# A change to a kernel

A Trainium2 kernel in raw Bass for eight cores. Each change is traced through the code before it is run; then its result is given, and at the end why.

## The inputs

From the reference program:

~~~python
D_MODEL = 1024
BATCH = 8
SEQ = 2048
DEPTH = 1
DEC_BATCH = 128
DEC_SEQ = 8
PAST_LEN = 16384
PAGE_SIZE = 128
MIX_WIDTH = D_MODEL
CONV_DIM = MIX_WIDTH // 2
CONV_GROUPS = 8
CONV_K = 3
HEADS_B = 8
HEAD_DIM_B = (MIX_WIDTH - CONV_DIM) // HEADS_B
CHUNK_DIM = HEADS_B * HEAD_DIM_B
CHUNK = 128
D_FF = ((8 * D_MODEL // 3 + 127) // 128) * 128
PLE_DIM = 256
IN_COLS = 3 * CONV_DIM + 2 * CHUNK_DIM
EPS = 1e-6
kernel_name = "hymba_conv_gmlp_macaron_step"
def setup_inputs(seed: int = 0) -> dict:
    key = jax.random.key(seed)
    ks = iter(jax.random.split(key, 40))
    f32 = jnp.float32
    def nrm(shape, scale):
        return jax.random.normal(next(ks), shape, f32) * scale
    def gain(shape):
        return 1.0 + 0.05 * jax.random.normal(next(ks), shape, f32)
    d = {}
    d["x_prompt"] = nrm((BATCH, SEQ, D_MODEL), 1.0)
    d["x_sample"] = nrm((DEC_BATCH, DEC_SEQ, D_MODEL), 1.0)
    d["p_prompt"] = nrm((DEPTH, BATCH, SEQ, PLE_DIM), 1.0)
    d["p_sample"] = nrm((DEPTH, DEC_BATCH, DEC_SEQ, PLE_DIM), 1.0)
    d["state_conv"] = nrm((DEPTH, DEC_BATCH, CONV_K - 1, CONV_DIM), 1.0)
    d["ffn1_pre_g"] = gain((DEPTH, D_MODEL))
    d["ffn1_post_g"] = gain((DEPTH, D_MODEL))
    d["ffn1_w_gate"] = nrm((DEPTH, D_MODEL, D_FF), D_MODEL ** -0.5)
    d["ffn1_w_up"] = nrm((DEPTH, D_MODEL, D_FF), D_MODEL ** -0.5)
    d["ffn1_w_down"] = nrm((DEPTH, D_FF, D_MODEL), D_FF ** -0.5)
    d["mix_pre_g"] = gain((DEPTH, D_MODEL))
    d["mix_post_g"] = gain((DEPTH, D_MODEL))
    d["w_in"] = nrm((DEPTH, D_MODEL, IN_COLS), D_MODEL ** -0.5)
    d["conv_w"] = nrm((DEPTH, CONV_K, CONV_DIM), CONV_K ** -0.5)
    d["v_norm_g"] = gain((DEPTH, HEADS_B, HEAD_DIM_B))
    d["w_s"] = nrm((DEPTH, HEADS_B, CHUNK, CHUNK), CHUNK ** -0.5)
    d["b_s"] = 1.0 + nrm((DEPTH, HEADS_B, CHUNK), 0.1)
    d["out_g_a"] = gain((DEPTH, CONV_DIM))
    d["out_g_b"] = gain((DEPTH, CHUNK_DIM))
    d["w_out"] = nrm((DEPTH, MIX_WIDTH, D_MODEL), MIX_WIDTH ** -0.5)
    d["ffn2_pre_g"] = gain((DEPTH, D_MODEL))
    d["ffn2_post_g"] = gain((DEPTH, D_MODEL))
    d["ffn2_w_gate"] = nrm((DEPTH, D_MODEL, D_FF), D_MODEL ** -0.5)
    d["ffn2_w_up"] = nrm((DEPTH, D_MODEL, D_FF), D_MODEL ** -0.5)
    d["ffn2_w_down"] = nrm((DEPTH, D_FF, D_MODEL), D_FF ** -0.5)
    d["ple_w_gate"] = nrm((DEPTH, D_MODEL, D_MODEL), D_MODEL ** -0.5)
    d["ple_w_proj"] = nrm((DEPTH, PLE_DIM, D_MODEL), PLE_DIM ** -0.5)
    d["ple_post_g"] = gain((DEPTH, D_MODEL))
    return d
~~~

## The kernel

This version passes the check below.

~~~python
import numpy as np
import concourse.bass as bass
import concourse.mybir as mybir
from concourse.bass_utils import run_bass_kernel_spmd
F32 = mybir.dt.float32
BF16 = mybir.dt.bfloat16
AF = mybir.ActivationFunctionType
ALU = mybir.AluOpType
AX = mybir.AxisListType
NCORES = 8
D = 1024
FF = 2816
NFF = 22
SEQ = 2048
NSAMP = 128
NTOK = SEQ + NSAMP
WMAX = 1152
PLE = 256
EPS = 1e-6
NSLOT = 8
SLOT_EL = 4096
NFILL = 44
BIGF = 13824
G1POST, GMPRE, GMPOST, G2PRE, G2POST, GPLE = range(6)
NGAIN = 6
CW, CGV, CGA, CGB, CG1 = 0, 12, 16, 20, 24
NGC = 32
_COLLECT = None
_USED = None
class Ev:
    __slots__ = ("sem", "val", "key", "idx")
    def __init__(self, sem, val, key, idx=None):
        self.sem, self.val, self.key, self.idx = sem, val, key, idx
def _flat(evs, out):
    for e in evs:
        if e is None:
            continue
        if isinstance(e, (list, tuple)):
            _flat(e, out)
        else:
            out.append(e)
    return out
class Eng:
    def __init__(self, nc, e, name):
        self.e, self.name = e, name
        self.sem = nc.alloc_semaphore("sem_" + name)
        self.n = 0
        self.idx = 0
        self.seen = {}
    def wait(self, *evs):
        best = {}
        for ev in _flat(evs, []):
            if ev.key not in best or best[ev.key].val < ev.val:
                best[ev.key] = ev
        for ev in best.values():
            if self.seen.get(ev.key, 0) >= ev.val:
                continue
            self.e.wait_ge(ev.sem, ev.val)
            self.seen[ev.key] = ev.val
            if _COLLECT is not None and ev.idx is not None:
                _COLLECT.add((ev.key, ev.idx))
    def mark(self, ins):
        self.idx += 1
        if _USED is not None and (self.name, self.idx) not in _USED:
            return Ev(self.sem, self.n, self.name, self.idx)
        self.n += 1
        ins.then_inc(self.sem, 1)
        return Ev(self.sem, self.n, self.name, self.idx)
class DmaSem:
    def __init__(self, nc, name):
        self.sem = nc.alloc_semaphore(name)
        self.name = name
        self.n = 0
    def add(self, ins):
        self.n += 16
        ins.then_inc(self.sem, 16)
        return Ev(self.sem, self.n, self.name)
class Bank:
    def __init__(self, ap):
        self.t = ap
        self.free = []
class Pass:
    def __init__(self, idx, rows, tiles, sample):
        self.idx, self.rows, self.tiles, self.sample = idx, rows, tiles, sample
        self.nb = len(rows)
    def blocks(self, ti):
        c0, w = self.tiles[ti]
        return list(range(c0 // 128, (c0 + w) // 128))
PASSES = [
    Pass(0, [128 * b for b in range(8)] + [SEQ], [(0, 384), (384, 384), (768, 384)], 8),
    Pass(1, [1024 + 128 * b for b in range(8)], [(0, 512), (512, 512)], None),
]
def build_program():
    nc = bass.Bass("TRN2", target_bir_lowering=False)
    def din(name, shape):
        return nc.dram_tensor(name, list(shape), F32, kind="ExternalInput").ap()
    def dout(name, shape):
        return nc.dram_tensor(name, list(shape), F32, kind="ExternalOutput").ap()
    x_d = din("x", [NTOK, D])
    xT_d = din("xT", [128, 8 * NTOK])
    pT_d = din("pT", [128, 2, NTOK])
    sc_d = din("sc", [128, 4, 32])
    gain_d = din("gain", [NGAIN, D])
    gcol_d = din("gcol", [128, NGC])
    gv_d = din("gv", [1, 512])
    w_d = din("w", [NFILL, 128, SLOT_EL])
    wsT_d = din("wsT", [128, 8, 128])
    wsS_d = din("wsS", [128, 8, 8])
    bs_d = din("bs", [2, 4, 128])
    y_d = dout("y", [NTOK, D])
    ncp_d = dout("ncp", [128, 8])
    ncs_d = dout("ncs", [128, 128])
    cvp_d = dout("cvp", [128, 512])
    cvs_d = dout("cvs", [128, 512])
    SP = Eng(nc, nc.sync, "sp")
    PE = Eng(nc, nc.tensor, "pe")
    ACT = Eng(nc, nc.scalar, "act")
    DVE = Eng(nc, nc.vector, "dve")
    POOL = Eng(nc, nc.gpsimd, "pool")
    h_t = nc.alloc_sbuf_tensor("h", [128, 9, D], F32)
    nT_t = nc.alloc_sbuf_tensor("nT", [128, 8, WMAX], BF16)
    big_t = nc.alloc_sbuf_tensor("big", [128, 2 * BIGF], BF16)
    ring_t = nc.alloc_sbuf_tensor("ring", [128, NSLOT, SLOT_EL], BF16)
    gain_t = nc.alloc_sbuf_tensor("gains", [128, 3, D], F32)
    zsc_t = nc.alloc_sbuf_tensor("zsc", [128, 2, D], F32)
    sg_t = nc.alloc_sbuf_tensor("sg", [128, 2, 512], F32)
    ident_t = nc.alloc_sbuf_tensor("ident", [128, 128], BF16)
    ones_t = nc.alloc_sbuf_tensor("ones", [128, 128], BF16)
    wmT_t = nc.alloc_sbuf_tensor("wmT", [128, 8, 128], BF16)
    wmTs_t = nc.alloc_sbuf_tensor("wmTs", [128, 8, 128], BF16)
    bbc_t = nc.alloc_sbuf_tensor("bbc", [128, 4, 128], F32)
    gc_t = nc.alloc_sbuf_tensor("gc", [128, NGC], F32)
    st_t = nc.alloc_sbuf_tensor("st", [128, 16, 4], F32)
    sv_t = nc.alloc_sbuf_tensor("sv", [128, 4, 3, 8], F32)
    carry_t = nc.alloc_sbuf_tensor("carry", [128, 4, 2], F32)
    sct_t = nc.alloc_sbuf_tensor("sct", [128, 4, 32], F32)
    ncv_t = nc.alloc_sbuf_tensor("ncv", [128, 4, 32], F32)
    bigf = big_t[:].bitcast(F32)
    hmid = big_t[:, 0:NFF * WMAX].rearrange("p (j s) -> p j s", j=NFF)
    ZR, YAB, MIXO = 0, 4608, 9216
    pT_v = bigf[:, 12672:12672 + 1152].bitcast(BF16).rearrange("p (k s) -> p k s", k=2)
    def nb(b, j0):
        return hmid[:, j0:j0 + 8, b * 128:(b + 1) * 128]
    def gb(b):
        i = b % 6
        return zsc_t[:, i - 4, :] if i >= 4 else bigf[:, 1024 * i:1024 * (i + 1)]
    ps = [nc.alloc_psum_tensor("ps%d" % i, [128, 1024], F32) for i in range(4)]
    banks = [Bank(ps[i // 2][:, 512 * (i % 2):512 * (i % 2) + 512]) for i in range(8)]
    rot = {"all": 0, "pair": 0, "tp": 0}
    def get_bank():
        b = banks[rot["all"] % 8]
        rot["all"] += 1
        assert b.free is not None
        PE.wait(b.free)
        b.free = None
        return b
    def get_tp():
        b = banks[6 + rot["tp"] % 2]
        rot["tp"] += 1
        assert b.free is not None
        PE.wait(b.free)
        b.free = None
        return b
    def get_pair():
        i = rot["pair"] % 3
        rot["pair"] += 1
        lo, hi = banks[2 * i], banks[2 * i + 1]
        assert lo.free is not None and hi.free is not None
        PE.wait(lo.free, hi.free)
        lo.free = hi.free = None
        return ps[i], lo, hi
    def mm_group(out_ap, pairs, wait=None, kwait=None):
        PE.wait(wait)
        n = len(pairs)
        ins = None
        for i, (l, r) in enumerate(pairs):
            if kwait is not None:
                PE.wait(kwait[i])
            ins = nc.tensor.matmul(out_ap, l, r, start=(i == 0), stop=(i == n - 1))
        return PE.mark(ins)
    def act(wait, **kw):
        ACT.wait(wait)
        return ACT.mark(nc.scalar.activation(**kw))
    def stt(wait, out, in0, scalar, in1, op0=ALU.mult, op1=ALU.mult):
        DVE.wait(wait)
        return DVE.mark(nc.vector.scalar_tensor_tensor(out=out, in0=in0, scalar=scalar, in1=in1, op0=op0, op1=op1))
    def tt(wait, out, in0, in1, op):
        DVE.wait(wait)
        return DVE.mark(nc.vector.tensor_tensor(out=out, in0=in0, in1=in1, op=op))
    def copy_v(wait, out, in_):
        DVE.wait(wait)
        return DVE.mark(nc.vector.tensor_copy(out, in_))
    slot_sem = [[DmaSem(nc, "slot%d_%d" % (i, hf)) for hf in range(2)] for i in range(NSLOT)]
    slot_rel = [None] * NSLOT
    fill_ev = {}
    wr = {"issued": 0, "used": 0, "limit": 2 * NFILL, "owed": 0}
    MAXFLY = 3
    FULL, HALF = SLOT_EL, SLOT_EL // 2
    FILL_W = [FULL] * 16 + [HALF] + [FULL] * 5 + [FULL] * 2 + [FULL] * 16 + [HALF] + [FULL] * 2 + [HALF]
    assert len(FILL_W) == NFILL
    def issue_next():
        f = wr["issued"]
        if f >= 2 * NFILL:
            return
        if f >= wr["limit"]:
            wr["owed"] += 1
            return
        s = f % NSLOT
        POOL.wait(slot_rel[s], fill_ev.get(f - MAXFLY))
        ev = []
        for o in range(0, FILL_W[f % NFILL], HALF):
            ev.append(slot_sem[s][o // HALF].add(
                nc.gpsimd.dma_start(out=ring_t[:, s, o:o + HALF], in_=w_d[f % NFILL, :, o:o + HALF])))
        fill_ev[f] = ev
        wr["issued"] += 1
    def pay_owed(wait):
        POOL.wait(wait)
        wr["limit"] = 2 * NFILL
        n, wr["owed"] = wr["owed"], 0
        for _ in range(n):
            issue_next()
    def release(f, ev):
        slot_rel[f % NSLOT] = ev
        issue_next()
    def next_fill():
        f = wr["used"]
        wr["used"] += 1
        return f, fill_ev[f]
    def slot(f, kw, n):
        return ring_t[:, f % NSLOT, 0:kw * n].rearrange("p (k n) -> p k n", k=kw)
    gain_sem = [DmaSem(nc, "gain%d" % i) for i in range(3)]
    gain_ev = {}
    def gain_load(i, wait=None):
        if i >= 2 * NGAIN:
            return
        SP.wait(wait)
        gain_ev[i] = gain_sem[i % 3].add(nc.sync.dma_start(
            out=gain_t[:, i % 3, :], in_=gain_d[i % NGAIN:i % NGAIN + 1, :].broadcast_to([128, D])))
    def gain(i):
        return gain_t[:, i % 3, :]
    st_n = {"i": 0}
    def rstd_of(src, junk, wait, n, c=1.0):
        e = st_n["i"] % 16
        st_n["i"] += 1
        s = st_t[:, e, :]
        e1 = act(wait, out=junk, in_=src, func=AF.Square, accum_out=s[:, 0:1])
        e2 = act([e1], out=s[:, 1:2], in_=s[:, 0:1], func=AF.Ln, bias=c * EPS, scale=c / n)
        e3 = act([e2], out=s[:, 2:3], in_=s[:, 1:2], func=AF.Exp, scale=-0.5)
        return s[:, 2:3], e3
    tq = []
    nT_ev = {}
    def queue_T(b, src, wait):
        tq.append((b, src, wait))
    def emit_T(bank_of, on_act=True):
        b, src, wait = tq.pop(0)
        bank = bank_of()
        o = bank.t.bitcast(BF16).rearrange("p (k s) -> p k s", k=8)
        PE.wait(wait, ev_ident)
        ins = None
        for k in range(8):
            ins = nc.tensor.transpose(o[:, k, :], src[:, k, :], ident_t[:])
        ev = PE.mark(ins)
        dst = nT_t[:, :, b * 128:(b + 1) * 128]
        if on_act:
            e = act([ev], out=dst, in_=o, func=AF.Copy)
        else:
            e = copy_v([ev], dst, o)
        bank.free = e
        nT_ev[b] = e
        return ev
    h_ev = {}
    def pre(b, gi, dst, junk_wait=None):
        r, e3 = rstd_of(h_t[:, b, :], dst, [h_ev[b], junk_wait], D)
        e = stt([e3, gain_ev[gi]], dst, h_t[:, b, :].rearrange("p (k s) -> p k s", k=8), r,
                gain(gi).rearrange("p (k s) -> p k s", k=8))
        return e
    pc = {"ev": None}
    def pchain(ins):
        pc["ev"] = POOL.mark(ins)
        POOL.wait(pc["ev"])
        return pc["ev"]
    CB = 10368
    wst_v = bigf[:, CB:CB + 1024].rearrange("p (h s) -> p h s", h=8)
    wss_v = bigf[:, CB + 1024:CB + 1088].rearrange("p (h s) -> p h s", h=8)
    mask_v = bigf[:, CB + 1088:CB + 1216]
    mbd_v = bigf[:, CB + 1216:CB + 1344]
    identf = bigf[:, CB + 1344:CB + 1472]
    h_sem = [DmaSem(nc, "h%d" % b) for b in range(9)]
    xt_sem = [DmaSem(nc, "xt%d" % i) for i in range(3)]
    hflat = h_t[:].rearrange("p b d -> p (b d)")
    XT = {(0, ti): hflat[:, 8 * c0:8 * (c0 + w)] for ti, (c0, w) in enumerate(PASSES[0].tiles)}
    XT[1, 0] = bigf[:, 8192:12288]
    XT[1, 1] = bigf[:, 4096:8192]
    xt_ev = {}
    def xt_load(P, ti, wait=None):
        c0, w = P.tiles[ti]
        SP.wait(wait)
        o = 8 * (c0 if P.idx == 0 else WMAX + c0)
        xt_ev[P.idx, ti] = xt_sem[ti].add(nc.sync.dma_start(out=XT[P.idx, ti], in_=xT_d[:, o:o + 8 * w]))
    def x_load(P, b, wait=None):
        SP.wait(wait)
        h_ev[b] = h_sem[b].add(nc.sync.dma_start(out=h_t[:, b, :], in_=x_d[P.rows[b]:P.rows[b] + 128, :]))
    c_sem = DmaSem(nc, "consts")
    gc_sem = DmaSem(nc, "gcol")
    xt_load(PASSES[0], 0)
    ev_gc = gc_sem.add(nc.sync.dma_start(out=gc_t[:], in_=gcol_d))
    ev_ones = pchain(nc.gpsimd.memset(ones_t[:], 1.0 / 512.0))
    pchain(nc.gpsimd.memset(identf, 0.0))
    ev_if = pchain(nc.gpsimd.affine_select(out=identf, in_=identf, compare_op=ALU.not_equal, fill=1.0, base=0,
                                           pattern=[[-1, 128]], channel_multiplier=1))
    pchain(nc.gpsimd.memset(mask_v, 1.0))
    pchain(nc.gpsimd.affine_select(out=mask_v, in_=mask_v, compare_op=ALU.is_ge, fill=0.0, base=0,
                                   pattern=[[1, 128]], channel_multiplier=-1))
    mbd3 = mbd_v.rearrange("p (q s) -> p q s", q=16)
    pchain(nc.gpsimd.memset(mbd_v, 1.0))
    pchain(nc.gpsimd.affine_select(out=mbd3, in_=mbd3, compare_op=ALU.is_ge, fill=0.0, base=0,
                                   pattern=[[-8, 16], [0, 8]], channel_multiplier=1))
    pchain(nc.gpsimd.affine_select(out=mbd3, in_=mbd3, compare_op=ALU.is_ge, fill=0.0, base=7,
                                   pattern=[[8, 16], [0, 8]], channel_multiplier=-1))
    pchain(nc.gpsimd.affine_select(out=mbd_v, in_=mbd_v, compare_op=ALU.is_ge, fill=0.0, base=0,
                                   pattern=[[1, 128]], channel_multiplier=-1))
    ev_pc = pchain(nc.gpsimd.memset(carry_t[:], 0.0))
    while wr["issued"] < NSLOT:
        issue_next()
    for ti in range(1, 3):
        xt_load(PASSES[0], ti, [fill_ev[ti - 1][0]])
    ev_ident = copy_v([ev_if], ident_t[:], identf)
    act([ev_ones], out=st_t[:, 0, 0:1], in_=ones_t[:, 0:1], func=AF.Ln)
    warm = banks[7]
    PE.wait(ev_ones)
    for _ in range(90):
        ins = nc.tensor.matmul(warm.t[:, 0:128], ones_t[:], ones_t[:], start=True, stop=True)
    warm.free = PE.mark(ins)
    const = {}
    def const_loads():
        c_sem.add(nc.sync.dma_start(out=wst_v, in_=wsT_d))
        c_sem.add(nc.sync.dma_start(out=wss_v, in_=wsS_d))
        c_sem.add(nc.sync.dma_start(out=sct_t[:], in_=sc_d))
        for hf in range(2):
            const["ev"] = c_sem.add(nc.sync.dma_start(out=bbc_t[64 * hf:64 * hf + 64, :, :],
                                                      in_=bs_d[hf:hf + 1, :, :].broadcast_to([64, 4, 128])))
    def late_consts():
        const["wm"] = tt([ev_pc, const["ev"]], wmT_t[:], wst_v, mask_v.unsqueeze(1).broadcast_to([128, 8, 128]),
                         ALU.mult)
        const["wms"] = tt([ev_pc, const["ev"]], wmTs_t[:].rearrange("p h (q t) -> p h q t", q=16),
                          wss_v.unsqueeze(2).broadcast_to([128, 8, 16, 8]),
                          mbd3.unsqueeze(1).broadcast_to([128, 8, 16, 8]), ALU.mult)
    def gcol(i):
        return gc_t[:, i:i + 1]
    sg_free = [None, None]
    sgc = {"i": 0}
    hm = {"ev": None}
    def gu_unit(P, f, fev, j0, ti, guard, hook=None):
        c0, w = P.tiles[ti]
        cols = slice(c0, c0 + w)
        evl = None
        for jj in range(2):
            j = j0 + jj
            sv = ring_t[:, f % NSLOT, 2048 * jj:2048 * jj + 2048]
            wg = sv[:, 0:1024].rearrange("p (k n) -> p k n", k=8)
            wu = sv[:, 1024:2048].rearrange("p (k n) -> p k n", k=8)
            kw = xn_ev.get((P.idx, ti))
            bg = get_bank()
            evg = mm_group(bg.t[:, 0:w], [(wg[:, k, :], nT_t[:, k, cols]) for k in range(8)],
                           wait=[fev[jj], [nT_ev[b] for b in P.blocks(ti)] if kw is None else None], kwait=kw)
            bu = get_bank()
            evl = mm_group(bu.t[:, 0:w], [(wu[:, k, :], nT_t[:, k, cols]) for k in range(8)])
            si = sgc["i"] % 2
            sgc["i"] += 1
            ev_s = act([evg, sg_free[si]], out=sg_t[:, si, 0:w], in_=bg.t[:, 0:w], func=AF.Silu)
            bg.free = ev_s
            hm["ev"] = tt([ev_s, evl, guard(j)], hmid[:, j, cols], bu.t[:, 0:w], sg_t[:, si, 0:w], ALU.mult)
            bu.free = hm["ev"]
            sg_free[si] = hm["ev"]
            if hook is not None and jj == hook[0]:
                hook[1]()
        return evl
    def gu_stage(P, heads, guard, hooks=None, order=None):
        hooks = hooks or {}
        hd = [next_fill() for _ in range(heads)]
        evl = None
        nt = len(P.tiles)
        for s, ti in order or [(s, ti) for ti in range(nt) for s in range(heads)]:
            f, fev = hd[s]
            while tq and any(b not in nT_ev for b in P.blocks(ti)):
                emit_T(get_bank)
            if s == heads - 1 and ti + 1 < nt:
                while tq and tq[0][0] in P.blocks(ti + 1):
                    emit_T(get_bank)
            evl = gu_unit(P, f, fev, 2 * s, ti, guard, hooks.get((s, ti)))
            if ti == nt - 1:
                release(f, evl)
        assert not tq
        for s in range(heads, NFF // 2):
            f, fev = next_fill()
            for ti in range(nt):
                evl = gu_unit(P, f, fev, 2 * s, ti, guard, hooks.get((s, ti)))
            release(f, evl)
    xn_ev = {}
    def x_square(P, ti, wait=None):
        c0, w = P.tiles[ti]
        X = XT[P.idx, ti].rearrange("p (k s) -> p k s", k=8)
        sq = []
        for i in range(0, 8, 2):
            o = nT_t[:, i:i + 2, c0:c0 + w]
            if (P.idx, ti) == (0, 0) and i % 4:
                sq.append(tt([xt_ev[P.idx, ti]], o, X[:, i:i + 2, :], X[:, i:i + 2, :], ALU.mult))
            else:
                sq.append(act([xt_ev[P.idx, ti], wait], out=o, in_=X[:, i:i + 2, :], func=AF.Square))
        return sq
    def x_stat(P, ti, sq, bank_of):
        c0, w = P.tiles[ti]
        bank = bank_of()
        PE.wait(ev_ones)
        ins = None
        for k in range(8):
            PE.wait(sq[k // 2])
            ins = nc.tensor.matmul(bank.t[:, 0:w], ones_t[:], nT_t[:, k, c0:c0 + w], start=(k == 0), stop=(k == 7))
        ev = PE.mark(ins)
        e1 = act([ev], out=bank.t[:, 0:w], in_=bank.t[:, 0:w], func=AF.Ln, bias=EPS, scale=0.5)
        return bank, act([e1], out=bank.t[:, 0:w], in_=bank.t[:, 0:w], func=AF.Exp, scale=-0.5)
    def x_apply(P, ti, bank, e2):
        c0, w = P.tiles[ti]
        X = XT[P.idx, ti].rearrange("p (k s) -> p k s", k=8)
        out = []
        for k in range(8):
            out.append(stt([e2, ev_gc], nT_t[:, k, c0:c0 + w], X[:, k, :], gcol(CG1 + k), bank.t[:, 0:w]))
        bank.free = out[-1]
        xn_ev[P.idx, ti] = out
        return out[-1]
    zfree = [None, None]
    def post_stat(b, pair, ev, c, j0):
        pt, lo, hi = pair
        return rstd_of(pt[:].rearrange("p (k s) -> p k s", k=8), nb(b, j0), [ev], D, c)
    def post_apply(b, pair, st, gi):
        pt, lo, hi = pair
        zi = b % 2
        r, e3 = st
        DVE.wait(h_ev[b])
        e = stt([e3, gain_ev[gi], zfree[zi]], zsc_t[:, zi, :], pt[:], r, gain(gi))
        lo.free = hi.free = e
        h_ev[b] = zfree[zi] = tt([e], h_t[:, b, :], h_t[:, b, :], zsc_t[:, zi, :], ALU.add)
        return e
    def proj_block(P, b, nk, lhs, per, fl, wait, release_as_used):
        pair = get_pair()
        pt, lo, hi = pair
        PE.wait(wait)
        ins = None
        if release_as_used:
            for k in range(nk):
                f, fev = fl[k // per]
                PE.wait(fev)
                sv = slot(f, per, 1024) if (k // per) * per + per <= nk else slot(f, nk - (k // per) * per, 1024)
                for o, half in ((lo, 0), (hi, 1)):
                    ins = nc.tensor.matmul(o.t, lhs(k), sv[:, k % per, half * 512:half * 512 + 512],
                                           start=(k == 0), stop=(k == nk - 1))
                if k % per == per - 1 or k == nk - 1:
                    ev = PE.mark(ins)
                    release(f, ev)
            return pair, ev
        for o, half in ((lo, 0), (hi, 1)):
            for k in range(nk):
                f, fev = fl[k // per]
                PE.wait(fev)
                sv = ring_t[:, f % NSLOT, (k % per) * 1024 + half * 512:(k % per) * 1024 + half * 512 + 512]
                ins = nc.tensor.matmul(o.t, lhs(k), sv, start=(k == 0), stop=(k == nk - 1))
        return pair, PE.mark(ins)
    def tok_stage(P, nk, nfl, lhs, wait, gpost, c, lag, j0, pre_fn, hooks=None):
        fl = [next_fill() for _ in range(nfl)]
        pend = None
        for b in range(P.nb):
            last = b == P.nb - 1
            pair, ev = proj_block(P, b, nk, lambda k, b=b: lhs(b, k), 4, fl, wait(b), last)
            if hooks and b in hooks:
                hooks[b]()
            st = post_stat(b, pair, ev, c, j0)
            while tq and tq[0][0] <= b - lag:
                emit_T(get_tp)
            e = post_apply(b, pair, st, gpost)
            if lag == 1:
                pre_fn(b, ev)
            else:
                if pend is not None:
                    pre_fn(*pend)
                pend = (b, ev)
        if pend is not None:
            pre_fn(*pend)
        return e
    vo_sem = DmaSem(nc, "vo")
    gv_sem = DmaSem(nc, "gv")
    o_sem = DmaSem(nc, "small")
    cnt = {"sq": 0, "v": 0, "vn": 0}
    carry = {"ev": ev_pc}
    def mixer(P):
        nt = len(P.tiles)
        wm = max(w for _, w in P.tiles)
        zt = [bigf[:, ZR + i * 4 * (wm + 2):ZR + (i + 1) * 4 * (wm + 2)].rearrange("p (c s) -> p c s", c=4)
              for i in range(2)]
        zs = bigf[:, ZR + 3088:ZR + 3728].rearrange("p (c q s) -> p c q s", c=4, q=16)
        yab = bigf[:, YAB:YAB + 4 * WMAX].rearrange("p (c s) -> p c s", c=4)
        mixo = bigf[:, MIXO:MIXO + 4 * WMAX].rearrange("p (c s) -> p c s", c=4)
        vn = [bigf[:, ZR + 256 * i:ZR + 256 * (i + 1)].bitcast(BF16) for i in range(8)]
        sq = [bigf[:, ZR + 2048 + 256 * i:ZR + 2304 + 256 * i].bitcast(BF16) for i in range(4)]
        gvb = bigf[:, ZR + 3072:ZR + 3584]
        vout = bigf[:, ZR + 3584:ZR + 4096]
        sqv = [sg_t[:, i, :] for i in range(2)]
        fC, evC = next_fill()
        fH, evH = next_fill()
        def proj(f, fev, ti, c):
            c0, w = P.tiles[ti]
            b = get_bank()
            sv = slot(f, 8, 512)
            ev = mm_group(b.t[:, 0:w], [(sv[:, k, c * 128:(c + 1) * 128], nT_t[:, k, c0:c0 + w]) for k in range(8)],
                          wait=[fev, [nT_ev[x] for x in P.blocks(ti)]])
            return b, ev
        def parts(ti):
            c0, w = P.tiles[ti]
            smp = P.sample is not None and P.sample in P.blocks(ti)
            return c0, w, (w - 128 if smp else w), smp
        conv_ev = {}
        ev_zi = None
        e_carry = carry["ev"]
        evl = None
        for ti in range(nt):
            c0, w, wp, smp = parts(ti)
            z = zt[ti % 2]
            if ti == 0:
                ev_zi = copy_v([e_carry, ev_pc], z[:, :, 0:2], carry_t[:])
            if smp:
                ev_zs = copy_v([const["ev"]], zs[:, :, :, 0:2], sct_t[:].rearrange("p c (q s) -> p c q s", q=16))
            ca = []
            for c in range(4):
                b, evl = proj(fC, evC, ti, c)
                e = act([evl, conv_ev.get(ti - 2)], out=z[:, c, 2:2 + wp], in_=b.t[:, 0:wp], func=AF.Copy)
                if smp:
                    e = act(None, out=zs[:, c, :, 2:10], in_=b.t[:, wp:w].rearrange("p (q s) -> p q s", q=16),
                            func=AF.Copy)
                b.free = e
                ca.append(e)
            if ti == nt - 1:
                release(fC, evl)
            zev = []
            for c in range(4):
                b, evl = proj(fH, evH, ti, c)
                e = tt([evl, ca[c]], z[:, c, 2:2 + wp], b.t[:, 0:wp], z[:, c, 2:2 + wp], ALU.mult)
                if smp:
                    zv = zs[:, c, :, 2:10]
                    e = tt(None, zv, b.t[:, wp:w].rearrange("p (q s) -> p q s", q=16), zv, ALU.mult)
                b.free = e
                zev.append(e)
            if ti == nt - 1:
                release(fH, evl)
            if ti == 0:
                while tq:
                    ev_T = emit_T(get_bank)
            if ti + 1 < nt:
                ev_zi2 = copy_v([zev[3], conv_ev.get(ti - 1)], zt[(ti + 1) % 2][:, :, 0:2], z[:, :, wp:wp + 2])
            else:
                e_carry = copy_v([zev[3]], carry_t[:], z[:, :, wp:wp + 2])
            ce = []
            for c in range(4):
                e = act([zev[c], ev_zi, ev_T], out=yab[:, c, c0:c0 + wp], in_=z[:, c, 2:2 + wp], func=AF.Copy,
                        scale=gcol(CW + 8 + c))
                if smp:
                    e = act(None, out=yab[:, c, c0 + wp:c0 + w].rearrange("p (q s) -> p q s", q=16),
                            in_=zs[:, c, :, 2:10], func=AF.Copy, scale=gcol(CW + 8 + c))
                ce.append(e)
            for sh, kk in ((1, 1), (2, 0)):
                for c in range(4):
                    o = yab[:, c, c0:c0 + wp]
                    e = stt([ce[c], ev_zi], o, z[:, c, 2 - sh:2 - sh + wp], gcol(CW + kk * 4 + c), o,
                            ALU.mult, ALU.add)
                    if smp:
                        o = yab[:, c, c0 + wp:c0 + w].rearrange("p (q s) -> p q s", q=16)
                        e = stt([ev_zs], o, zs[:, c, :, 2 - sh:10 - sh], gcol(CW + kk * 4 + c), o, ALU.mult, ALU.add)
                    ce[c] = e
            conv_ev[ti] = ce
            if smp:
                e_ncv = copy_v([zev], ncv_t[:].rearrange("p c (q s) -> p c q s", q=16), zs[:, :, :, 8:10])
                SP.wait(e_ncv)
                o_sem.add(nc.sync.dma_start(out=ncs_d, in_=ncv_t[:].rearrange("p c s -> p (c s)")))
            if ti + 1 < nt:
                ev_zi = ev_zi2
        carry["ev"] = e_carry
        conv_all = [conv_ev[nt - 1], e_carry]
        if P.sample is not None:
            conv_all.append(e_ncv)
        if P.idx == 1:
            SP.wait(e_carry)
            o_sem.add(nc.sync.dma_start(out=ncp_d, in_=carry_t[:].rearrange("p c s -> p (c s)")))
        SP.wait(conv_all)
        ev_gv = gv_sem.add(nc.sync.dma_start(out=gvb, in_=gv_d.broadcast_to([128, 512])))
        fV, evV = next_fill()
        fB, evB = next_fill()
        fU, evU = next_fill()
        sq_free = [conv_all] * 4
        sqv_free = [None, None]
        vn_free = [None] * 8
        rs_free = zfree
        out_blk = P.sample if P.sample is not None else 7
        vo_ev = {"ev": None}
        y_ev = {}
        stat_pend = []
        norm_ev = {}
        def square(src, w, ev):
            i = cnt["sq"] % 4
            cnt["sq"] += 1
            e = act([ev, sq_free[i]], out=sq[i][:, 0:w], in_=src, func=AF.Square)
            return i, e
        def stat(sqs, w, bank_of=get_bank):
            bank = bank_of()
            for c, (i, e) in enumerate(sqs):
                PE.wait(e)
                ins = nc.tensor.matmul(bank.t[:, 0:w], ones_t[:], sq[i][:, 0:w], start=(c == 0), stop=(c == 3))
                sq_free[i] = PE.mark(ins)
            return bank, sq_free[i]
        def rstd_bc(bank, ev, dst, w, wait):
            e1 = act([ev, wait], out=dst[:, 0:w], in_=bank.t[:, 0:w], func=AF.Ln, bias=EPS, scale=1.0)
            bank.free = e1
            return act([e1], out=dst[:, 0:w], in_=dst[:, 0:w], func=AF.Exp, scale=-0.5)
        def vblock(b, vslots, prev):
            bank = get_bank()
            sv = slot(fV, 8, 512)
            ev = mm_group(bank.t, [(nT_t[:, k, b * 128:(b + 1) * 128], sv[:, k, :]) for k in range(8)],
                          wait=[evV, nT_ev[b]])
            i = cnt["v"] % 4
            qi = cnt["v"] % 2
            cnt["v"] += 1
            s = sv_t[:, i, :, :]
            e1 = act([ev, sqv_free[qi]], out=sqv[qi], in_=bank.t, func=AF.Square)
            DVE.wait(e1)
            e2 = DVE.mark(nc.vector.tensor_reduce(out=s[:, 0, :], in_=sqv[qi].rearrange("p (h d) -> p h d", h=8),
                                                  axis=AX.X, op=ALU.add))
            sqv_free[qi] = e2
            e3 = act([e2], out=s[:, 1, :], in_=s[:, 0, :], func=AF.Ln, bias=EPS, scale=1.0 / 64.0)
            e4 = act([e3], out=s[:, 2, :], in_=s[:, 1, :], func=AF.Exp, scale=-0.5)
            return b, bank, s, e4, ev
        def vfinish(b, bank, s, e4, ev):
            k = cnt["vn"] % 8
            cnt["vn"] += 1
            rb = s[:, 2, :].unsqueeze(2).broadcast_to([128, 8, 64])
            src = bank.t.rearrange("p (h d) -> p h d", h=8)
            e = tt([e4, vn_free[k], conv_all], vn[k].rearrange("p (h d) -> p h d", h=8), src, rb, ALU.mult)
            if b == out_blk:
                e5 = tt(None, vout.rearrange("p (h d) -> p h d", h=8), src, rb, ALU.mult)
                bank.free = e5
                e6 = tt([e5, ev_gv], vout, vout, gvb, ALU.mult)
                SP.wait(e6)
                vo_ev["ev"] = vo_sem.add(nc.sync.dma_start(out=cvs_d if P.sample is not None else cvp_d, in_=vout))
            else:
                bank.free = e
            return k, e
        def norm_tile(ti, bank_of=get_bank):
            c0, w = P.tiles[ti]
            par = ti % 2
            ra, rb = zsc_t[:, par, 0:512], zsc_t[:, par, 512:1024]
            ya, yb, ev_u = y_ev[ti]
            e_b = rstd_bc(*stat(yb, w, bank_of), rb, w, rs_free[par])
            e = None
            for c in range(8):
                src = yab[:, c, c0:c0 + w] if c < 4 else mixo[:, c - 4, c0:c0 + w]
                e = stt([ya if c < 4 else e_b, ev_u], nT_t[:, c, c0:c0 + w], src, gcol(CGA + c if c < 4 else CGB + c - 4),
                        (ra if c < 4 else rb)[:, 0:w])
            rs_free[par] = e
            for b in P.blocks(ti):
                norm_ev[b] = e
        for ti in range(nt):
            c0, w, wp, smp = parts(ti)
            blks = P.blocks(ti)
            vs = []
            prev = None
            for b in blks:
                cur = vblock(b, vs, prev)
                if prev is not None:
                    vs.append(vfinish(*prev))
                prev = cur
            vs.append(vfinish(*prev))
            if ti == nt - 1:
                release(fV, prev[4])
            if ti >= 1:
                norm_tile(ti - 1)
            sqa = []
            for c in range(4):
                b, evl = proj(fB, evB, ti, c)
                y = yab[:, c, c0:c0 + w]
                e = tt([evl], y, b.t[:, 0:w], y, ALU.mult)
                b.free = e
                sqa.append(square(y, w, e))
            if ti == nt - 1:
                release(fB, evl)
            for c in range(4):
                bank = get_bank()
                ins = None
                for i, b in enumerate(blks):
                    k, e = vs[i]
                    PE.wait(e, const["wms"] if b == P.sample else const["wm"])
                    wmx = wmTs_t if b == P.sample else wmT_t
                    for half in range(2):
                        hh = 2 * c + half
                        ins = nc.tensor.matmul(bank.t[64 * half:64 * half + 64, i * 128:(i + 1) * 128],
                                               vn[k][:, hh * 64:(hh + 1) * 64], wmx[:, hh, :], start=True, stop=True)
                evm = PE.mark(ins)
                npb = wp // 128
                e = stt([evm, const["ev"]], mixo[:, c, c0:c0 + wp].rearrange("p (n s) -> p n s", n=npb),
                        bank.t[:, 0:wp].rearrange("p (n s) -> p n s", n=npb), gcol(CGV + c),
                        bbc_t[:, c, :].unsqueeze(1).broadcast_to([128, npb, 128]), ALU.mult, ALU.add)
                if smp:
                    e = stt(None, mixo[:, c, c0 + wp:c0 + w].rearrange("p (q s) -> p q s", q=16),
                            bank.t[:, wp:w].rearrange("p (q s) -> p q s", q=16), gcol(CGV + c),
                            bbc_t[:, c, 0:8].unsqueeze(1).broadcast_to([128, 16, 8]), ALU.mult, ALU.add)
                bank.free = e
                mix_e = e
            for k, _ in vs:
                vn_free[k] = evm
            e_a = rstd_bc(*stat(sqa, w), zsc_t[:, ti % 2, 0:512], w, rs_free[ti % 2])
            sqb = []
            for c in range(4):
                b, evl = proj(fU, evU, ti, c)
                y = mixo[:, c, c0:c0 + w]
                e = tt([evl, mix_e], y, b.t[:, 0:w], y, ALU.mult)
                b.free = e
                sqb.append(square(y, w, e))
            y_ev[ti] = (e_a, sqb, evl)
        release(fU, evl)
        def tail():
            norm_tile(nt - 1, get_tp)
        return norm_ev, tail, vo_ev["ev"]
    pt_sem = DmaSem(nc, "pT")
    y_sem = [DmaSem(nc, "y%d" % b) for b in range(9)]
    out_ev = {}
    def ple(P, N, base, pT_ev, groups):
        fg = [next_fill() for _ in range(2)]
        fp, evp = next_fill()
        nxt = {"stt": None}
        h_free.clear()
        gate_ev = {}
        xs = {}
        ev_T = None
        for gi, grp in enumerate(groups):
            lastg = gi == len(groups) - 1
            sig = {}
            for b in grp:
                while tq and b not in nT_ev:
                    ev_T = emit_T(get_tp)
                pair, ev = proj_block(P, b, 8, lambda k, b=b: nT_t[:, k, b * 128:(b + 1) * 128], 4, fg, [nT_ev[b]],
                                      lastg and b == grp[-1])
                gate_ev[b] = ev
                if N is not None and gi == 2 and b == grp[0]:
                    xs["st"] = x_stat(N, 0, xs["sq"], get_tp)
                pt, lo, hi = pair
                e = act([ev, gb_guard(b)], out=gb(b), in_=pt[:], func=AF.Sigmoid)
                lo.free = hi.free = e
                sig[b] = e
                if gi == 0 and b == grp[-1]:
                    while tq:
                        ev_T = emit_T(get_tp)
                del nT_ev[b]
            if N is not None and gi == 0:
                xt_load(N, 0, [ev_T])
                xt_load(N, 1)
            zev = {}
            for b in grp:
                pair = get_pair()
                pt, lo, hi = pair
                PE.wait(evp, pT_ev)
                ins = None
                for o, half in ((lo, 0), (hi, 1)):
                    for k in range(2):
                        sv = ring_t[:, fp % NSLOT, k * 1024 + half * 512:k * 1024 + half * 512 + 512]
                        ins = nc.tensor.matmul(o.t, pT_v[:, k, b * 128:(b + 1) * 128], sv, start=(k == 0), stop=(k == 1))
                ev = PE.mark(ins)
                zev[b] = tt([ev, sig[b]], gb(b), pt[:], gb(b), ALU.mult)
                lo.free = hi.free = zev[b]
                if lastg and b == grp[-1]:
                    release(fp, ev)
            if N is not None and gi == 1:
                xs["sq"] = x_square(N, 0, [gate_ev[3]])
            st = {}
            for b in grp:
                st[b] = rstd_of(gb(b), sg_t[:].rearrange("p a s -> p (a s)"), [zev[b]], D)
            if N is not None and gi == 2:
                xs["ev"] = x_apply(N, 0, *xs["st"])
            for b in grp:
                r, e3 = st[b]
                e = stt([e3, gain_ev[base + GPLE]], gb(b), gb(b), r, gain(base + GPLE))
                nxt["stt"] = e
                e = tt([e], gb(b), gb(b), h_t[:, b, :], ALU.add)
                SP.wait(e)
                out_ev[b] = y_sem[b].add(nc.sync.dma_start(out=y_d[P.rows[b]:P.rows[b] + 128, :], in_=gb(b)))
                if N is not None and b < N.nb:
                    h_free[b] = e
        gain_load(base + GPLE + 3, [nxt["stt"]])
    guards = {"zsc": None}
    h_free = {}
    def gb_guard(b):
        return [guards["zsc"] if b % 6 >= 4 else None, out_ev.get(b - 6) if b >= 6 else None]
    x_apply(PASSES[0], 0, *x_stat(PASSES[0], 0, x_square(PASSES[0], 0), get_bank))
    def start_mid(ti):
        def f():
            x_apply(PASSES[0], ti, *x_stat(PASSES[0], ti, x_square(PASSES[0], ti), get_bank))
        return f
    def start_loads():
        SP.wait(fill_ev[3], xn_ev[0, 2][-1])
        gain_load(0)
        gain_load(1)
        for b in range(9):
            x_load(PASSES[0], b)
            if b == 2:
                const_loads()
        gain_load(2)
    def next_mid():
        e = x_apply(PASSES[1], 1, *x_stat(PASSES[1], 1, x_square(PASSES[1], 1), get_bank))
        SP.wait(e)
        for b in range(PASSES[1].nb):
            x_load(PASSES[1], b, [h_free[b]])
    for P in PASSES:
        base = P.idx * NGAIN
        N = PASSES[P.idx + 1] if P.idx == 0 else None
        def guard1(j, P=P):
            if P.idx == 0:
                return None
            lo, hi = j * 576 // 1024, (j * 576 + 575) // 1024
            evs = [out_ev.get(x + 6 if x < 3 else x) for x in range(lo, hi + 1) if x < 4]
            if hi >= 4:
                evs += [xn_ev[1, 1][-1], xn_ev[1, 0][-1]]
            return evs
        def guard_none(j):
            return None
        if P.idx == 0:
            gu_stage(P, 2, guard1, {(0, 0): (0, start_mid(1)), (1, 0): (1, start_mid(2)), (2, 0): (0, start_loads),
                                    (8, 0): (0, late_consts)},
                     [(0, 0), (0, 1), (1, 0), (1, 1), (0, 2), (1, 2)])
        else:
            gu_stage(P, 3, guard1, {(0, 0): (1, next_mid)})
        xn_ev.clear()
        def pre_mid(gi, j0):
            def f(b, ev_d):
                e = pre(b, gi, nb(b, j0), ev_d)
                queue_T(b, nb(b, j0), e)
                last_pre["ev"] = e
            return f
        last_pre = {"ev": None}
        nT_ev.clear()
        tok_stage(P, NFF, 6, lambda b, k: hmid[:, k, b * 128:(b + 1) * 128], lambda b: [hm["ev"]],
                  base + G1POST, 4.0, 1, 14, pre_mid(base + GMPRE, 14))
        gain_load(base + G2PRE, [last_pre["ev"]])
        gain_load(base + G2POST, [last_pre["ev"]])
        norm_ev, tail, vo_last = mixer(P)
        ACT.wait(vo_last)
        nT_ev.clear()
        tok_stage(P, 8, 2, lambda b, k: nT_t[:, k, b * 128:(b + 1) * 128], lambda b: [norm_ev[b]],
                  base + GMPOST, 1.0, 3, 0, pre_mid(base + G2PRE, 0), {0: tail})
        gain_load(base + GPLE, [last_pre["ev"]])
        gain_load(base + NGAIN + G1POST, [last_pre["ev"]])
        POOL.wait(vo_last, last_pre["ev"])
        w = P.tiles[-1][0] + P.tiles[-1][1]
        pT_ev = None
        for i, r0 in enumerate(sorted(set([P.rows[0]] + ([P.rows[8]] if P.nb == 9 else [])))):
            n = 1024 if i == 0 else 128
            pT_ev = pt_sem.add(nc.gpsimd.dma_start(out=pT_v[:, :, i * 1024:i * 1024 + n], in_=pT_d[:, :, r0:r0 + n]))
        gu_stage(P, 3, guard_none)
        if N is not None:
            wr["limit"] = NFILL + 3
        def cast(b, ev_d):
            e = copy_v([h_ev[b], ev_d], nb(b, 14), h_t[:, b, :].rearrange("p (k s) -> p k s", k=8))
            queue_T(b, nb(b, 14), e)
        nT_ev.clear()
        tok_stage(P, NFF, 6, lambda b, k: hmid[:, k, b * 128:(b + 1) * 128], lambda b: [hm["ev"]],
                  base + G2POST, 4.0, 1, 14, cast)
        gain_load(base + NGAIN + GMPRE, [h_ev[P.nb - 1]])
        guards["zsc"] = h_ev[P.nb - 1]
        groups = [[0, 1, 2], [3, 4, 5], [6, 7, 8]] if P.nb == 9 else [[0, 1, 2], [3, 4, 5], [6, 7]]
        ple(P, N, base, pT_ev, groups)
        if N is not None:
            pay_owed([xt_ev[1, 1]])
        zfree[0], zfree[1] = out_ev[4], out_ev[5]
    for ds in [o_sem, vo_sem] + y_sem:
        SP.wait(Ev(ds.sem, ds.n, ds.name))
    assert wr["used"] == 2 * NFILL and wr["issued"] == 2 * NFILL
    return nc
def build_two_pass():
    global _COLLECT, _USED
    _COLLECT, _USED = set(), None
    build_program()
    _USED, _COLLECT = _COLLECT, None
    try:
        return build_program()
    finally:
        _USED = None
_CACHE = {}
def kernel(**inputs):
    f32 = np.float32
    g = lambda k: np.asarray(inputs[k], dtype=f32)
    xp, xsm = g("x_prompt"), g("x_sample")
    pp, psm = g("p_prompt")[0], g("p_sample")[0]
    scv = g("state_conv")[0]
    def cols(v, n):
        return v.reshape(n, 128).T
    gcol = np.concatenate([cols(g("conv_w")[0], 12), cols(g("v_norm_g")[0], 4), cols(g("out_g_a")[0], 4),
                           cols(g("out_g_b")[0], 4), cols(g("ffn1_pre_g")[0], 8)], axis=1)
    gain = np.stack([g("ffn1_post_g")[0], g("mix_pre_g")[0], g("mix_post_g")[0],
                     g("ffn2_pre_g")[0], g("ffn2_post_g")[0], g("ple_post_g")[0]])
    W = np.zeros((NFILL, 128, SLOT_EL), f32)
    def kp(w):
        return w.reshape(w.shape[0] // 128, 128, w.shape[1]).transpose(1, 0, 2)
    def put(f, a):
        W[f, :, 0:a.shape[1] * a.shape[2]] = a.reshape(128, -1)
    def put_gu(f, wg, wu):
        a, b = kp(wg), kp(wu)
        for j in range(NFF):
            o = 2048 * (j % 2)
            W[f + j // 2, :, o:o + 1024] = a[:, :, j * 128:(j + 1) * 128].reshape(128, 1024)
            W[f + j // 2, :, o + 1024:o + 2048] = b[:, :, j * 128:(j + 1) * 128].reshape(128, 1024)
    def put_k4(f, w):
        a = kp(w)
        for s in range(0, a.shape[1], 4):
            put(f + s // 4, a[:, s:s + 4, :])
    put_gu(0, g("ffn1_w_gate")[0], g("ffn1_w_up")[0])
    put_k4(11, g("ffn1_w_down")[0])
    win = kp(g("w_in")[0])
    for i, blk in enumerate([1, 2, 4, 0, 3]):
        put(17 + i, win[:, :, blk * 512:(blk + 1) * 512])
    put_k4(22, g("w_out")[0])
    put_gu(24, g("ffn2_w_gate")[0], g("ffn2_w_up")[0])
    put_k4(35, g("ffn2_w_down")[0])
    put_k4(41, g("ple_w_gate")[0])
    put(43, kp(g("ple_w_proj")[0]))
    ws = g("w_s")[0]
    shared = {
        "gain": gain, "gcol": gcol, "gv": g("v_norm_g")[0].reshape(1, 512), "w": W,
        "wsT": ws.transpose(2, 0, 1),
        "wsS": np.tile(ws[:, 0:8, 0:8].transpose(2, 0, 1), (16, 1, 1)),
        "bs": g("b_s")[0].reshape(4, 2, 128).transpose(1, 0, 2),
    }
    shared = {k: np.ascontiguousarray(v, dtype=f32) for k, v in shared.items()}
    in_maps = []
    for c in range(NCORES):
        m = dict(shared)
        m["x"] = np.ascontiguousarray(np.concatenate([xp[c], xsm[16 * c:16 * c + 16].reshape(128, D)], axis=0))
        xT = m["x"].T.reshape(8, 128, NTOK).transpose(1, 0, 2)
        m["xT"] = np.ascontiguousarray(np.concatenate(
            [xT[:, :, [r + i for b in P.blocks(ti) for r in [P.rows[b]] for i in range(128)]].reshape(128, -1)
             for P in PASSES for ti in range(len(P.tiles))], axis=1))
        p = np.concatenate([pp[c], psm[16 * c:16 * c + 16].reshape(128, PLE)], axis=0)
        m["pT"] = np.ascontiguousarray(p.T.reshape(2, 128, NTOK).transpose(1, 0, 2))
        s = scv[16 * c:16 * c + 16].reshape(16, 2, 4, 128)
        m["sc"] = np.ascontiguousarray(s.transpose(3, 2, 0, 1).reshape(128, 4, 32))
        in_maps.append(m)
    if "nc" not in _CACHE:
        _CACHE["nc"] = build_two_pass()
    res = run_bass_kernel_spmd(_CACHE["nc"], in_maps, core_ids=list(range(NCORES)))
    R = res.results
    y_prompt = np.stack([np.asarray(R[c]["y"])[:SEQ] for c in range(NCORES)]).astype(f32)
    y_sample = np.concatenate([np.asarray(R[c]["y"])[SEQ:].reshape(16, 8, D) for c in range(NCORES)]).astype(f32)
    ncp = np.stack([np.asarray(R[c]["ncp"]).reshape(128, 4, 2).transpose(2, 1, 0).reshape(2, 512)
                    for c in range(NCORES)])[None].astype(f32)
    ncs = np.concatenate([np.asarray(R[c]["ncs"]).reshape(128, 4, 16, 2).transpose(2, 3, 1, 0).reshape(16, 2, 512)
                          for c in range(NCORES)])[None].astype(f32)
    cvp = np.stack([np.asarray(R[c]["cvp"]).reshape(128, 8, 64) for c in range(NCORES)])[None].astype(f32)
    cvs = np.concatenate([np.asarray(R[c]["cvs"]).reshape(16, 8, 8, 64) for c in range(NCORES)])[None].astype(f32)
    return (y_prompt, y_sample, ncp, ncs, cvp, cvs)
~~~

## The check

Each version is built for the chip and then run in the instruction-level simulator with its race detector on. The run must end, and the outputs must be finite and agree with the reference within bounds. A version can fail by a data race, a semaphore race, a deadlock, NaN or inf, wrong values, a read of memory that it has not written, or a refusal by the build. The simulator fills memory that was never written with NaN and refuses most reads of bytes that still belong to an earlier tile.

## Change 1, to the kernel above

~~~diff
--- before.py
+++ after.py
@@ -304,7 +304,9 @@
     gc_sem = DmaSem(nc, "gcol")
     xt_load(PASSES[0], 0)
     ev_gc = gc_sem.add(nc.sync.dma_start(out=gc_t[:], in_=gcol_d))
+    xt_load(PASSES[0], 1)
     ev_ones = pchain(nc.gpsimd.memset(ones_t[:], 1.0 / 512.0))
+    issue_next()
     pchain(nc.gpsimd.memset(identf, 0.0))
     ev_if = pchain(nc.gpsimd.affine_select(out=identf, in_=identf, compare_op=ALU.not_equal, fill=1.0, base=0,
                                            pattern=[[-1, 128]], channel_multiplier=1))
@@ -322,15 +324,15 @@
     ev_pc = pchain(nc.gpsimd.memset(carry_t[:], 0.0))
     while wr["issued"] < NSLOT:
         issue_next()
-    for ti in range(1, 3):
-        xt_load(PASSES[0], ti, [fill_ev[ti - 1][0]])
+    xt_load(PASSES[0], 2, [fill_ev[1][0]])
     ev_ident = copy_v([ev_if], ident_t[:], identf)
     act([ev_ones], out=st_t[:, 0, 0:1], in_=ones_t[:, 0:1], func=AF.Ln)
-    warm = banks[7]
-    PE.wait(ev_ones)
-    for _ in range(90):
-        ins = nc.tensor.matmul(warm.t[:, 0:128], ones_t[:], ones_t[:], start=True, stop=True)
-    warm.free = PE.mark(ins)
+    def warm_up(n):
+        PE.wait(ev_ones, banks[7].free)
+        for _ in range(n):
+            ins = nc.tensor.matmul(banks[7].t[:, 0:128], ones_t[:], ones_t[:], start=True, stop=True)
+        banks[7].free = PE.mark(ins)
+    warm_up(120)
     const = {}
     def const_loads():
         c_sem.add(nc.sync.dma_start(out=wst_v, in_=wsT_d))
@@ -650,12 +652,15 @@
             else:
                 bank.free = e
             return k, e
-        def norm_tile(ti, bank_of=get_bank):
+        def norm_stat(ti, bank_of=get_bank):
+            c0, w = P.tiles[ti]
+            par = ti % 2
+            return rstd_bc(*stat(y_ev[ti][1], w, bank_of), zsc_t[:, par, 512:1024], w, rs_free[par])
+        def norm_apply(ti, e_b):
             c0, w = P.tiles[ti]
             par = ti % 2
             ra, rb = zsc_t[:, par, 0:512], zsc_t[:, par, 512:1024]
-            ya, yb, ev_u = y_ev[ti]
-            e_b = rstd_bc(*stat(yb, w, bank_of), rb, w, rs_free[par])
+            ya, _, ev_u = y_ev[ti]
             e = None
             for c in range(8):
                 src = yab[:, c, c0:c0 + w] if c < 4 else mixo[:, c - 4, c0:c0 + w]
@@ -678,7 +683,7 @@
             if ti == nt - 1:
                 release(fV, prev[4])
             if ti >= 1:
-                norm_tile(ti - 1)
+                e_b = norm_stat(ti - 1)
             sqa = []
             for c in range(4):
                 b, evl = proj(fB, evB, ti, c)
@@ -712,10 +717,13 @@
                 mix_e = e
             for k, _ in vs:
                 vn_free[k] = evm
-            e_a = rstd_bc(*stat(sqa, w), zsc_t[:, ti % 2, 0:512], w, rs_free[ti % 2])
+            if ti >= 1:
+                norm_apply(ti - 1, e_b)
             sqb = []
             for c in range(4):
                 b, evl = proj(fU, evU, ti, c)
+                if c == 1:
+                    e_a = rstd_bc(*stat(sqa, w), zsc_t[:, ti % 2, 0:512], w, rs_free[ti % 2])
                 y = mixo[:, c, c0:c0 + w]
                 e = tt([evl, mix_e], y, b.t[:, 0:w], y, ALU.mult)
                 b.free = e
@@ -723,7 +731,7 @@
             y_ev[ti] = (e_a, sqb, evl)
         release(fU, evl)
         def tail():
-            norm_tile(nt - 1, get_tp)
+            norm_apply(nt - 1, norm_stat(nt - 1, get_tp))
         return norm_ev, tail, vo_ev["ev"]
     pt_sem = DmaSem(nc, "pT")
     y_sem = [DmaSem(nc, "y%d" % b) for b in range(9)]
@@ -758,6 +766,8 @@
             if N is not None and gi == 0:
                 xt_load(N, 0, [ev_T])
                 xt_load(N, 1)
+            if N is not None and gi == 2:
+                xs["ev"] = x_apply(N, 0, *xs["st"])
             zev = {}
             for b in grp:
                 pair = get_pair()
@@ -778,8 +788,6 @@
             st = {}
             for b in grp:
                 st[b] = rstd_of(gb(b), sg_t[:].rearrange("p a s -> p (a s)"), [zev[b]], D)
-            if N is not None and gi == 2:
-                xs["ev"] = x_apply(N, 0, *xs["st"])
             for b in grp:
                 r, e3 = st[b]
                 e = stt([e3, gain_ev[base + GPLE]], gb(b), gb(b), r, gain(base + GPLE))
@@ -794,7 +802,9 @@
     h_free = {}
     def gb_guard(b):
         return [guards["zsc"] if b % 6 >= 4 else None, out_ev.get(b - 6) if b >= 6 else None]
-    x_apply(PASSES[0], 0, *x_stat(PASSES[0], 0, x_square(PASSES[0], 0), get_bank))
+    first = x_stat(PASSES[0], 0, x_square(PASSES[0], 0), get_bank)
+    warm_up(36)
+    x_apply(PASSES[0], 0, *first)
     def start_mid(ti):
         def f():
             x_apply(PASSES[0], ti, *x_stat(PASSES[0], ti, x_square(PASSES[0], ti), get_bank))
@@ -808,8 +818,11 @@
             if b == 2:
                 const_loads()
         gain_load(2)
+    nx = {}
+    def next_square():
+        nx["sq"] = x_square(PASSES[1], 1)
     def next_mid():
-        e = x_apply(PASSES[1], 1, *x_stat(PASSES[1], 1, x_square(PASSES[1], 1), get_bank))
+        e = x_apply(PASSES[1], 1, *x_stat(PASSES[1], 1, nx["sq"], get_bank))
         SP.wait(e)
         for b in range(PASSES[1].nb):
             x_load(PASSES[1], b, [h_free[b]])
@@ -831,7 +844,7 @@
                                     (8, 0): (0, late_consts)},
                      [(0, 0), (0, 1), (1, 0), (1, 1), (0, 2), (1, 2)])
         else:
-            gu_stage(P, 3, guard1, {(0, 0): (1, next_mid)})
+            gu_stage(P, 3, guard1, {(0, 0): (1, next_square), (1, 0): (1, next_mid)})
         xn_ev.clear()
         def pre_mid(gi, j0):
             def f(b, ev_d):
~~~

### Trace

1. The hunks in order.
- Start-up: `xt_load(PASSES[0], 1)` moves ahead without a wait (`xt_sem[1]`, `hflat[:, 3072:6144]`). One `issue_next()` moves between Pool memsets (ring slot 0).
- Warm-up: becomes `warm_up(n)` on bank 7, run with 120 and later 36. Tile 2's load keeps its wait on `fill_ev[1][0]`.
- `norm_tile` splits into `norm_stat` (an `sq` read, one bank, `zsc_t[:, par, 512:1024]`) and `norm_apply` (writes nT, `rs_free`, `norm_ev`).
- In the tile loop, `norm_stat(ti - 1)` stays in place and `norm_apply` moves after the mixing matmuls.
- `e_a`, which holds `stat(sqa)`, moves inside the U loop at `c == 1`.
- `tail` calls both halves with `get_tp`.
- `ple`: `x_apply(N, 0)` moves ahead of the projection in group 2.
- `first` splits stat from apply around `warm_up(36)`.
- `next_mid` splits: `next_square` at (0,0), the rest at (1,0).

2. Start-up loads. Does anything touch `hflat[:, 3072:6144]` before tile 1's DMA? Nothing but the `xt_load` DMAs writes `h_t` until `x_load`, which `start_loads` issues behind `SP.wait(fill_ev[3], xn_ev[0, 2][-1])`. DVE runs tile 1's apply before tile 2's, so that wait covers tile 1's reads too. The readers wait on `xt_ev[P.idx, ti]`, and `xt_sem[1]` has no second DMA in flight.

3. The early fill. With f = 0, `slot_rel[0]` is None and `fill_ev.get(-3)` is None, so no wait is emitted. The later `while wr["issued"] < NSLOT` issues fills 1 to 7. Slot 0 is filled once, as before.

4. Warm-up. The first call sees `banks[7].free == []`, which `_flat` accepts. The second waits on PE's own earlier mark, which belongs to an instruction already issued, so it can complete. `first` came from `get_bank` with `rot["all"] = 0`, that is bank 0, while `warm_up` writes bank 7. Bank 0 has `free = None` until `x_apply`, and nobody takes a bank in between. The operands are `ones_t`, already waited for through `ev_ones`.

5. The norm split. `norm_stat(0)` at ti = 1 writes `zsc_t[:, 0, 512:1024]` after `rs_free[0]`. `norm_apply(0, e_b)` reads it through the wait on `e_b`. Between them, `vblock` is done, the B loop writes `yab` only in tile 1's columns, and the mixing writes `mixo` only in tile 1's columns. The nT write in tile 0's columns waits on `ev_u`, tile 0's last U group, and PE matmuls complete in program order, so the V and B reads are covered as well. The name `e_b` is assigned before use, and no other line of that loop rebinds it.

6. `zsc_t` halves at ti = 2. `e_a` writes `zsc_t[:, 0, 0:512]` behind `rs_free[0]`, set by `norm_apply(0)` during ti = 1. At ti = 1 the parity is 1, disjoint from what `norm_apply(0)` reads. The later placement of `norm_apply` therefore leaves this dependency whole.

7. The `sq` ring with `e_a` moved. There are four buffers, `for i in range(4)`, and `i = cnt["sq"] % 4`. Take pass 0, ti = 0, with the count at 0. The B loop runs `sqa.append(square(y, w, e))` four times, filling sq[0] to sq[3] and leaving the count at 4. `stat(sqa)` used to follow here, before any U square, and stored PE marks in `sq_free[0..3]`. Can a U square now come before it?

8. Trip c = 0 of the U loop. `proj(fU, evU, 0, 0)` is issued and the `if c == 1` branch is skipped. DVE multiplies `mixo`, then `square` takes i = 4 % 4 = 0 and writes sq[0] under the waits `[ev, sq_free[0]]`. At this moment `sq_free[0]` is still `conv_all`, from `sq_free = [conv_all] * 4`. Nothing in it concerns a PE read of sqa[0].

9. Trip c = 1. PE runs the second projection and then `stat(sqa)`. Its first matmul reads sq[0] after `PE.wait(e)`, where e is the B square's event for sqa[0]. ACT's new write of sq[0] carries a later event, which PE does not wait for. Could PE be ordered behind that write by another route? The stat's bank, and the bank of U trip 1, were last used eight allocations back, by B or mixing work; their `free` events precede the U square. The events of sqa[1] to sqa[3] are earlier ACT instructions too. In the opposite direction, ACT's write waits for DVE's product, itself behind PE's trip 0 projection, which precedes the stat matmul. So the PE read and the ACT write of sq[0] have no order in either direction.

10. Later trips. At c = 1 the square goes to sq[1] after `stat` has set `sq_free[1]`, so sq[1] to sq[3] are protected. Only sq[0] suffers, and it does so each tile: eight squares per tile bring the index back to 0. At ti = 1, `sq_free[0]` is the mark of `norm_stat(0)`, again before the new sqa[0]. If ACT gets there first, the conv-half statistic sums the square of the gated half in place of conv channel group 0, so values would be wrong too. This is the secondary effect of the same fault.

11. `ple` move. `x_apply(N, 0, *xs["st"])` writes nT columns 0:512. The gates of blocks 0 to 3 that read them precede the stat matmul on PE, and `e2` follows that matmul. The tp bank is held from `x_stat` and released by the last stt; the x data lies in `bigf[:, 8192:12288]`, untouched by gb. No gap shows here.

12. `next_square`. It runs on tile 1 (columns 512:1024) behind `xt_ev[1, 1]`, while tile 0's matmuls read columns 0:512. Its result is used at hook (1,0), before the first s >= 3 unit. `guard1` first looks up `xn_ev[1, 1]` at j = 7, since 7·576 + 575 = 4607 gives hi = 4, and j = 7 belongs to s = 3. The key exists by then. `tail` takes only `get_tp` banks, as before.

13. Weighing. The one fault is the sq[0] reuse in steps 7 to 9, present from the first mixer tile of pass 0 and independent of luck as far as ordering goes. A race detector should meet it before any output comparison; wrong values rank second. The forecast is a data race between ACT's write and PE's read of sq[0].

Verdict before the run: it fails with a data race (chance of passing: 3 in 100).

### Result

The version failed with a data race.

~~~text
RaceCondition: Single-core race (core 0)
WRITE(big) without proper synchronization with prior op READ(big) which is PE instruction #1993, but this WRITE is only synchronized with PE instructions through #1984.
Prior Instruction I-3329 :  PE Matmult out=[dt.float32@ps2_set+512:[[1024, 128], [1, 384]]] in=[dt.bfloat16@big_set+4096:[[27648, 128], [1, 384]], dt.bfloat16@ones_set:[[128, 128], [1, 128]]] start_tensor_calc=True stop_tensor_calc=False tile_size=(128, 128) tile_position=(0, 0) 
Current Instruction I-3317 : ACT Activation out=[dt.bfloat16@big_set+4096:[[27648, 128], [1, 384]]] in=[dt.float32@big_set+9216:[[13824, 128], [1, 384]], 0, 1, 0] func=ActivationFunctionType.Square  update:S[sem_act]++1
~~~

## Trying a fix

Step 8 found this: the ACT Square I-3317 is U trip 0's write of sq[0], and PE's read I-3329, #1993, is the first `stat(sqa)` matmul; the write knows PE only through #1984. Here `stat(sqa)` is to precede that square in program order, yet stay behind a U projection.

~~~diff
--- before.py
+++ after.py
@@ -723,5 +723,5 @@
             for c in range(4):
                 b, evl = proj(fU, evU, ti, c)
-                if c == 1:
+                if c == 0:
                     e_a = rstd_bc(*stat(sqa, w), zsc_t[:, ti % 2, 0:512], w, rs_free[ti % 2])
                 y = mixo[:, c, c0:c0 + w]
~~~

At c = 0 the statistic follows the first U projection and sets all four `sq_free` entries before any U square asks for one, so each square waits for its reader. The statistic waits only for B squares, so no cycle appears; its bank is released by Ln at once, and the number of banks taken is unchanged. The remaining risk is a hidden race in the split norm, the moved `x_apply` or `next_square`, whose orders all appear closed. Chance of passing: 93 in 100.

The patched version passed the check.

The run confirms that the reordered statistic closes the race and that no other hunk trips the simulator's check; the patched version was not run on a chip, and no hunk was tested alone. It cures the fault, giving up one U projection ahead of `stat(sqa)`. Holding back only the first U square until after the stat would also do. "Waits only for B squares" is false: `PE.wait(b.free)` also waits for the stat's bank.

## Why change 1 failed

The rule, from the code and message: a buffer's rewrite must be ordered after its pending read. Here nothing else gives that order for sq[0], so the event in `sq_free` when the next `square` takes the buffer must cover that read. Before the change, `stat(sqa)` ahead of the U loop stored those PE marks. The Trainium skill's architecture overview says engines synchronize only through semaphores, so a chip could sum the wrong square; this was not run on one.

The trace in hindsight. The forecast was right. Steps 7 to 9 decided it, and they hold.

The secondary effect in step 10, wrong values from the same overwrite, cannot arise in the patched version, because its c = 0 square waits for the mark of the stat that reads `sqa`. The passing check also finds no fault in the other moved pieces of steps 2 to 6, 11 and 12, in the simulator only. The failing run alone says nothing of the `ple` move or `next_square`, which come later.

To carry over. When a consumer of a rotating buffer is moved later past new producers, count the allocations between each fill and its read against the ring size, and check which release event the first reuse actually waits on.
